# Scratch buffers and step timing of the query-rank and index-key norm work, the index-key projection chunking, the first decay step, and the place of the first attention query projection

A Trainium2 kernel in Tile, reviewed for correctness before it was run.

## The reference

~~~python
import math
import jax, jax.numpy as jnp
from jax import lax
import numpy as np
D_MODEL = 2048
BATCH = 1
SEQ = 512
DEPTH = 1
CHUNK = 64
EPS = 1e-6
A_HEADS = 8
A_HEAD_DIM = 128
A_WIDTH = A_HEADS * A_HEAD_DIM
B_HEADS = 8
B_HEAD_DIM = 128
B_WIDTH = B_HEADS * B_HEAD_DIM
Q_RANK = 512
KV_RANK = 256
IDX_HEADS = 16
IDX_DIM = 128
TOPK_MAX = 256
Q_BLOCK = 128
REL_BUCKETS = 32
REL_MAX_DIST = 128
SPLIT_SIZES = (A_WIDTH, A_WIDTH, A_WIDTH, A_WIDTH,
               Q_RANK, KV_RANK, IDX_DIM, IDX_HEADS, B_WIDTH,
               D_MODEL, D_MODEL)
SPLIT_POINTS = tuple(sum(SPLIT_SIZES[:i + 1]) for i in range(len(SPLIT_SIZES) - 1))
IN_WIDTH = sum(SPLIT_SIZES)
kernel_name = 'hgrn2_dsa_gated_hybrid_block'
F32 = jnp.float32
def rmsnorm(x, w):
    x32 = x.astype(F32)
    y = x32 * lax.rsqrt(jnp.mean(x32 * x32, axis=-1, keepdims=True) + EPS) * w.astype(F32)
    return y.astype(x.dtype)
def layernorm(x, w, b):
    x32 = x.astype(F32)
    mu = jnp.mean(x32, axis=-1, keepdims=True)
    var = jnp.mean(jnp.square(x32 - mu), axis=-1, keepdims=True)
    y = (x32 - mu) * lax.rsqrt(var + EPS) * w.astype(F32) + b.astype(F32)
    return y.astype(x.dtype)
def t5_bucket(rel):
    half = REL_BUCKETS // 2
    max_exact = half // 2
    base = jnp.where(rel > 0, half, 0)
    n = jnp.abs(rel)
    large = max_exact + (jnp.log(jnp.maximum(n, 1).astype(F32) / max_exact)
                         / math.log(REL_MAX_DIST / max_exact) * (half - max_exact)).astype(jnp.int32)
    large = jnp.minimum(large, half - 1)
    return base + jnp.where(n < max_exact, n, large)
def hgrn2_recurrence(q, k, log_f, v):
    b_, s_, h_, dk = q.shape
    dv = v.shape[-1]
    nc = s_ // CHUNK
    def to_chunks(t):
        return jnp.moveaxis(t.reshape(b_, nc, CHUNK, h_, t.shape[-1]), 1, 0)
    causal = jnp.tril(jnp.ones((CHUNK, CHUNK), bool))
    def step(state, inp):
        q_c, k_c, g_c, v_c = inp
        cum = jnp.cumsum(g_c, axis=1)
        inter = jnp.einsum('bthk,bhkv->bthv', q_c * jnp.exp(cum), state)
        diff = cum[:, :, None] - cum[:, None, :]
        decay = jnp.exp(jnp.where(causal[None, :, :, None, None], diff, -jnp.inf))
        scores = jnp.einsum('bthk,bshk,btshk->bhts', q_c, k_c, decay)
        intra = jnp.einsum('bhts,bshv->bthv', scores, v_c)
        last = cum[:, -1]
        new_state = (jnp.exp(last)[..., None] * state
                     + jnp.einsum('bshk,bshv->bhkv', k_c * jnp.exp(last[:, None] - cum), v_c))
        return new_state, inter + intra
    init = jnp.zeros((b_, h_, dk, dv), F32)
    _, out = lax.scan(step, init, (to_chunks(q), to_chunks(k), to_chunks(log_f), to_chunks(v)))
    return jnp.moveaxis(out, 0, 1).reshape(b_, s_, h_, dv)
def hgrn2_branch(a_q, a_f, a_i, a_g, lb, gnorm_w):
    b_, s_, _ = a_q.shape
    shp = (b_, s_, A_HEADS, A_HEAD_DIM)
    q = (jax.nn.silu(a_q.astype(F32)) * A_HEAD_DIM ** -0.5).reshape(shp)
    f = lb + (1.0 - lb) * jax.nn.sigmoid(a_f.astype(F32))
    k = (1.0 - f).reshape(shp)
    log_f = jnp.log(f).reshape(shp)
    v = a_i.astype(F32).reshape(shp)
    o = hgrn2_recurrence(q, k, log_f, v)
    o = rmsnorm(o, gnorm_w).reshape(b_, s_, A_WIDTH)
    return (o * jax.nn.silu(a_g.astype(F32))).astype(a_q.dtype)
def dsa_branch(c_q, c_kv, k_idx_raw, w_idx_raw, b_g, q_norm_w, kv_norm_w, w_uq, w_qidx,
               w_ukv, kidx_norm_w, kidx_norm_b, rel_bias, topk):
    b_, s_, _ = c_q.shape
    nb = s_ // Q_BLOCK
    cq = rmsnorm(c_q, q_norm_w)
    q = (cq @ w_uq).reshape(b_, s_, B_HEADS, B_HEAD_DIM)
    q_idx = (cq @ w_qidx).reshape(b_, s_, IDX_HEADS, IDX_DIM)
    kv = (rmsnorm(c_kv, kv_norm_w) @ w_ukv).reshape(b_, s_, B_HEADS, 2 * B_HEAD_DIM)
    k, v = kv[..., :B_HEAD_DIM], kv[..., B_HEAD_DIM:]
    k_idx = layernorm(k_idx_raw, kidx_norm_w, kidx_norm_b).astype(F32)
    w_idx = w_idx_raw.astype(F32) * (IDX_HEADS ** -0.5 * IDX_DIM ** -0.5)
    key_chunk = jnp.arange(s_) // CHUNK
    bias_table = rel_bias.astype(F32)
    def to_blocks(t):
        return jnp.moveaxis(t.reshape((b_, nb, Q_BLOCK) + t.shape[2:]), 1, 0)
    def attend_block(inp):
        q_blk, qi_blk, wi_blk, t0 = inp
        t_pos = t0 + jnp.arange(Q_BLOCK)
        rel_scores = jax.nn.relu(jnp.einsum('bthd,bsd->bths', qi_blk.astype(F32), k_idx))
        score = jnp.einsum('bths,bth->bts', rel_scores, wi_blk)
        visible = key_chunk[None, :] <= (t_pos // CHUNK)[:, None]
        score = jnp.where(visible[None], score, -jnp.inf)
        top_val, top_idx = lax.top_k(score, topk)
        valid = jnp.isfinite(top_val)
        k_sel = jax.vmap(lambda kk, ii: kk[ii])(k, top_idx)
        v_sel = jax.vmap(lambda vv, ii: vv[ii])(v, top_idx)
        logits = jnp.einsum('bthd,btkhd->bthk', q_blk, k_sel).astype(F32) * B_HEAD_DIM ** -0.5
        bias = jnp.moveaxis(bias_table[t5_bucket(top_idx - t_pos[None, :, None])], -1, 2)
        logits = jnp.where(valid[:, :, None, :], logits + bias, -jnp.inf)
        probs = jax.nn.softmax(logits, axis=-1).astype(v.dtype)
        return jnp.einsum('bthk,btkhd->bthd', probs, v_sel)
    out = lax.map(attend_block, (to_blocks(q), to_blocks(q_idx), to_blocks(w_idx),
                                 jnp.arange(nb, dtype=jnp.int32) * Q_BLOCK))
    out = jnp.moveaxis(out, 0, 1).reshape(b_, s_, B_WIDTH)
    return out * jax.nn.silu(b_g)
def setup_inputs(seed: int = 0) -> dict:
    key = jax.random.key(seed)
    ks = jax.random.split(key, 20)
    nrm = lambda k, shape, scale: jax.random.normal(k, shape, F32) * scale
    return {
        'x': nrm(ks[0], (BATCH, SEQ, D_MODEL), 1.0),
        'norm_w': 1.0 + nrm(ks[1], (DEPTH, D_MODEL), 0.02),
        'w_in': nrm(ks[2], (DEPTH, D_MODEL, IN_WIDTH), D_MODEL ** -0.5),
        'lb_table': nrm(ks[3], (DEPTH + 1, A_WIDTH), 0.1),
        'gnorm_a': 1.0 + nrm(ks[4], (DEPTH, A_HEAD_DIM), 0.02),
        'q_norm_w': 1.0 + nrm(ks[5], (DEPTH, Q_RANK), 0.02),
        'kv_norm_w': 1.0 + nrm(ks[6], (DEPTH, KV_RANK), 0.02),
        'w_uq': nrm(ks[7], (DEPTH, Q_RANK, B_WIDTH), Q_RANK ** -0.5),
        'w_qidx': nrm(ks[8], (DEPTH, Q_RANK, IDX_HEADS * IDX_DIM), Q_RANK ** -0.5),
        'w_ukv': nrm(ks[9], (DEPTH, KV_RANK, 2 * B_WIDTH), KV_RANK ** -0.5),
        'kidx_norm_w': 1.0 + nrm(ks[10], (DEPTH, IDX_DIM), 0.02),
        'kidx_norm_b': nrm(ks[11], (DEPTH, IDX_DIM), 0.02),
        'w_pa': nrm(ks[12], (DEPTH, A_WIDTH, D_MODEL), A_WIDTH ** -0.5),
        'w_pb': nrm(ks[13], (DEPTH, B_WIDTH, D_MODEL), B_WIDTH ** -0.5),
        'w_out': nrm(ks[14], (DEPTH, D_MODEL, D_MODEL), D_MODEL ** -0.5),
        'rel_bias': nrm(ks[15], (REL_BUCKETS, B_HEADS), 0.5),
        'final_norm_w': 1.0 + nrm(ks[16], (D_MODEL,), 0.02),
    }
def reference(x, norm_w, w_in, lb_table, gnorm_a, q_norm_w, kv_norm_w, w_uq, w_qidx, w_ukv,
              kidx_norm_w, kidx_norm_b, w_pa, w_pb, w_out, rel_bias, final_norm_w):
    s_ = x.shape[1]
    topk = min(TOPK_MAX, s_ // 4)
    lb_all = jnp.cumsum(jax.nn.softmax(lb_table.astype(F32), axis=0), axis=0)
    for layer in range(DEPTH):
        h = rmsnorm(x, norm_w[layer])
        proj = h @ w_in[layer]
        (a_q, a_f, a_i, a_g, c_q, c_kv, k_idx_raw, w_idx_raw, b_g, m_a, m_b) = jnp.split(
            proj, SPLIT_POINTS, axis=-1)
        y_a = hgrn2_branch(a_q, a_f, a_i, a_g, lb_all[layer], gnorm_a[layer])
        y_b = dsa_branch(c_q, c_kv, k_idx_raw, w_idx_raw, b_g, q_norm_w[layer], kv_norm_w[layer],
                         w_uq[layer], w_qidx[layer], w_ukv[layer], kidx_norm_w[layer],
                         kidx_norm_b[layer], rel_bias, topk)
        merged = (jax.nn.sigmoid(m_a) * (y_a @ w_pa[layer])
                  + jax.nn.sigmoid(m_b) * (y_b @ w_pb[layer]))
        x = x + merged @ w_out[layer]
    return rmsnorm(x, final_norm_w)
_drawn_inputs = setup_inputs
def setup_inputs(seed=0):
    import zlib
    import numpy as np
    out = dict(_drawn_inputs(seed))
    spreads = {}
    factors = {'norm_w': 4.827,
     'lb_table': 8.0,
     'gnorm_a': 8.0,
     'q_norm_w': 8.0,
     'kv_norm_w': 8.0,
     'kidx_norm_w': 8.0,
     'kidx_norm_b': 8.0,
     'rel_bias': 3.052,
     'final_norm_w': 2.902}
    for name, (base, spread) in spreads.items():
        noise = np.random.default_rng([zlib.crc32(name.encode()), seed]).standard_normal(out[name].shape)
        drawn = base * np.exp(spread * noise) if base else spread * noise
        out[name] = __import__('jax').numpy.asarray(drawn.astype(out[name].dtype))
    for name, factor in factors.items():
        out[name] = (out[name] * factor).astype(out[name].dtype)
    return out
~~~

## The kernel before

This version passed the check below.

Parts that the change does not touch are left out, as marked.

~~~python
import math
from collections import deque
from contextlib import ExitStack
from types import SimpleNamespace
import numpy as np
import concourse.bass as bass
import concourse.tile as tile
from concourse import mybir
from concourse._compat import with_exitstack
import concourse._compat as _compat
START_ORDER = """
        tu00 tu01 sq00 y00 tu02 sq01 y01 tu03 y02 xh00 y03 fh0 xl00 xh01 hh00 fl0 xh03 lh00 fh1 xl01
        hl00 add0 xh02 fl1 tu11 sq10 tu10 lh01 y11 hl01 sq11 y10 tu12 xl02 hh01 xh10 tu13 xh11 xl10
        hl10 fh2 hh10 xl11 hh11 y13 fh3 hl11 add1 xl03 lh10 y12 xh13 hh02 rt0 lh03 fl3 sq20 hh13
        lh11 fl2 sq21 lh02 hl03 hl13 xh12 add2 xl13 hl02 rt2 sq30 rc2 hh12 rc0 sc20 hh03 sc21 sq31
        hl12 tu21 xl12 tu23 add3 y21 rt3 tu20 rt1 lh13 rc3 rc1 y20 sc30 lh12 dg1 tu22 y23 sc31 tu30
        y22 tu31 xh21 y30 tu33 xh23 tu32 y31 xh30 sp1 dg0 hl21 xh20 y32 sp0 hl30 xl20 xh32 hh21 v0
        rr1 xl32 xh22 hl20 v1 wi0 hl32 y33 hh30 sy10 xh33 hh20 rr0 wh0 lh20 xl33 hh32 xl22 xh31 hl33
        sy01 zh10 lh33 wh1 sy00 hh23 lh22 xl31 zh00 lh32 xl21 zh01 hl23 wl0 hl22 hh31 wi1 lh31 xl23
        lh21 zl00 hl31 xl30 hh33 zl10 lh23 hh22 sy11 lh30 wl1 zh11 zl01 zl11 sy13 wi2 zh13 sy02 zh02
        zl02 sy12 sy03 zh12 v3 zl12 zh03 wi3 v2 zl13 zl03
"""
# ... lines 23 to 31 left out
FR = mybir.dt.float32r
AF = mybir.ActivationFunctionType
OP = mybir.AluOpType
PSUM = bass.MemoryType.PSUM
DRAM = bass.MemoryType.DRAM
U8 = mybir.dt.uint8
T, D = 512, 2048
NK = D // 128
H, HD = 8, 128
EPS = 1e-6
NEG = -1e30
GONE = -3e38
WCAP = 1024
STILL, MOVED, RANK = 16, 48, 16
EVEN = 0
MO = (0, 128, 384, 768)
@with_exitstack
def hybrid_block(ctx, tc, x, norm_w, w_in, lb_table, gnorm_a, q_norm_w, kv_norm_w, w_uq,
# ... lines 50 to 52 left out
    V, A, G, PE, SP = nc.vector, nc.scalar, nc.gpsimd, nc.tensor, nc.sync
# ... lines 54 to 56 left out
    const = ctx.enter_context(tc.tile_pool(name="const", bufs=1))
    wpool = ctx.enter_context(tc.tile_pool(name="weights", bufs=3))
    xpool = ctx.enter_context(tc.tile_pool(name="xt", bufs=1))
    mmp = ctx.enter_context(tc.tile_pool(name="mmp", bufs=4, space=PSUM))
    sdp = ctx.enter_context(tc.tile_pool(name="sdp", bufs=4, space=PSUM))
    dram = ctx.enter_context(tc.tile_pool(name="scratch", bufs=1, space=DRAM))
    ctx.enter_context(tc.manual_schedule())
    def bank(name):
        return sdp.tile([128, 512], F32, name=name, tag="sd")
    def split(hi, lo, src):
        A.activation(hi, src, AF.Copy)
        V.tensor_tensor(lo, src, hi.bitcast(F32), op=OP.subtract)
# ... lines 69 to 74 left out
    ones_r = const.tile([128, 128], FR, name="ones_r")
    ones = ones_r.bitcast(F32)
    cols = const.tile([128, 32], F32, name="cols")
# ... lines 78 to 80 left out
    lb = const.tile([128, H], F32, name="lb")
    oml = const.tile([128, H], F32, name="oml")
    widx = const.tile([128, 4, 16], F32, name="widx")
    const.tile([128, 16], F32, name="gap")
    c_qw, c_kvw, c_iw, c_ib, c_gw = cols[:, 16:20], cols[:, 20:22], cols[:, 22:23], cols[:, 23:24], cols[:, 24:25]
    ya_d = dram.tile([2, H, 128, T], F32, name="ya_d")
    yb_d = dram.tile([2, H, 128, T], F32, name="yb_d")
    t5_d = dram.tile([H, 384], F32, name="t5_d")
    gate_d = dram.tile([48, 128, T], F32, name="gate_d")
    bh_d = dram.tile([128, H * 384], F32, name="bh_d")
    m21_d = dram.tile([2, 128, 8, 256], F32, name="m21_d")
    ckv_d = dram.tile([2, 128, T], F32, name="ckv_d")
    cq_d = dram.tile([4, 128, T], F32, name="cq_d")
    kx_d = dram.tile([128, T], F32, name="kx_d")
    v_d = dram.tile([128, 4, 256], F32, name="v_d")
    qf_d = dram.tile([2, 4, 128, T], F32, name="qf_d")
    pools = {}
    def enter(name, side=None, space=None):
        cm = tc.tile_pool(name=name, bufs=1, side=side, reuse_waits="tile")
# ... lines 100 to 103 left out
    R = SimpleNamespace(load=0.0, chunk=0)
# ... lines 105 to 107 left out
    def load(i):
        parts, kc, n = specs[i][:3]
        t = wpool.tile([128, WCAP], F32, name="wr", bufs=2)
# ... lines 111 to 118 left out
    def weight_places(at):
        return [wpool.tile([128, WCAP + 64], FR, name=name)[:, at:at + WCAP] for name in ("wh", "wl")]
    def pair_sums(t, at):
        b = t.rearrange("p (q n) -> p q n", q=4)
        sv = R.g.tile([128, 4, 256], F32, name="sv", bufs=R.sv)
# ... lines 124 to 127 left out
        bh = R.g.tile([128, 3, 256], FR, name="bh", bufs=3)
        bl = R.g.tile([128, 3, 256], FR, name="bl", bufs=3)
# ... lines 130 to 191 left out
    def feat_job(src, col, ntile, nk, kc, rhs, evac, before=None, width=T, after=None, place=0,
# ... lines 193 to 197 left out
        def run():
            if before:
                before()
            ps = [mmp.tile([128, T], F32, name="acc")[:, 0:width] for _ in range(ntile)]
# ... lines 202 to 223 left out
    def x_places(name):
        two = xpool.tile([128, 8, T], FR, name=f"{name}2")
        return [xpool.tile([128, 4, T], FR, name=f"{name}{k}") for k in range(2)] + [two[:, 0:4, :], two[:, 4:8, :]]
    xh, xl = x_places("xh"), x_places("xl")
    def x_rhs(k):
        return xh[k // 4][:, k % 4, :], xl[k // 4][:, k % 4, :]
    def start():
# ... lines 231 to 233 left out
        ident = p0.tile([128, 128], F32, name="ident")
        A.dma_start(ident, c_ident)
        HF = D // 2
        nw = p0.tile([128, 128], F32, name="nw")[0:16, :]
        wc = p0.tile([128, 16], F32, name="wc")
        xs = [R.x.tile([128, 2048 + 64 * (t == EVEN)], F32, name=f"x{t}", tag=f"s{t}") for t in range(4)]
        xs = [[x[:, 0:HF], x[:, HF:D]] for x in xs]
        R.ys = [R.x.tile([128, 2048], F32, name=f"y{g}", tag=f"s{4 + g}").rearrange(
            "p (t j n) -> p t j n", t=4, j=4) for g in range(4)]
        sq = p0.tile([128, HF], mybir.dt.bfloat16, name="sq")
        st = p0.tile([128, 4, 4], F32, name="st")
        rows = p0.tile([128, 128], F32, name="rows")
        diag = p0.tile([128, 128], F32, name="diag")
        G.memset(rows, 1.0)
        G.tensor_copy(ones_r, rows)
        wh = [p0.tile([128, 4, 272], FR, name=f"fh{i}") for i in range(4)]
        wl = [p0.tile([128, 4, 272], FR, name=f"fl{i}") for i in range(4)]
# ... lines 251 to 255 left out
        def load_w(i):
            raw[i] = p0.tile([128, 4, 272], F32, name=f"fr{i}")
# ... lines 258 to 270 left out
        warm = mmp.tile([128, T], F32, name="acc")
# ... lines 272 to 280 left out
        v = hg[0, "v"] = R.v0.tile([128, 4, 256], F32, name="hv")
# ... lines 282 to 314 left out
        def low(t, g):
            V.tensor_tensor(xl[g][:, :, tokens(t)], y_of(t, g), xh[g][:, :, tokens(t)].bitcast(F32), op=OP.subtract)
        def fh(g):
            A.activation(wh[g], raw[g], AF.Copy)
        def fl(g):
            V.tensor_tensor(wl[g], raw[g], wh[g].bitcast(F32), op=OP.subtract)
        def product(t, g, xp, wp):
            if t not in accs:
                accs[t], done[t] = mmp.tile([128, T], F32, name="acc"), 0
# ... lines 324 to 333 left out
        def dg(t):
            spreads[t] = diag, p0.tile([128, 128], F32, name=f"rrow{t}", tag=("rrow", "nw")[t]), None
            V.tensor_scalar(spreads[t][0], ident, factor(t, 3), None, op0=OP.mult)
        def sp(t):
            spreads[t] = *spreads[t][:2], bank("pt")
            PE.matmul(spreads[t][2][:, 0:128], ones, spreads[t][0], start=True, stop=True)
        def rr(t):
            V.tensor_copy(spreads[t][1], spreads[t][2][:, 0:128])
# ... lines 342 to 349 left out
        def weights_low(i):
            t, hi, lo = split_weights[i]
            V.tensor_tensor(lo, t, hi.bitcast(F32), op=OP.subtract)
            halves[i] = tuple(a.rearrange("p (k n) -> p k n", k=specs[i][1]) for a in (hi, lo))
            issued[1] = i + 1
            load_ahead()
# ... lines 356 to 375 left out
    def open_branches():
# ... lines 377 to 379 left out
        R.M = R.s.tile([128, 1280], F32, name="M")
        R.ckh = R.s.tile([128, 2, T], FR, name="ckh")
        R.ckl = R.s.tile([128, 2, T], FR, name="ckl")
        R.ident = R.s.tile([128, 128], F32, name="ident")
        R.levels = R.s.tile([128, 6, 32], U8, name="levels")
        SP.dma_start(R.ident, c_ident)
        lev = R.q.tile([128, 6, 32], F32, name="lev", tag="bf")
# ... lines 387 to 389 left out
        R.ckv = R.i.tile([128, 2, T], F32, name="ckv")
        for p in (3, 2):
            for n in "fkq":
                hg[p, n] = place(p, [128, 2, T], F32, "h" + n, "h" + n)
        lanes["hgrn"].append(early_gen())
    def t5_gen():
        rb = R.i.tile([128, H], F32, name="rb")
        rbs = [R.i.tile([128, H], FR, name=f"rb{i}") for i in "hl"]
        oh = R.i.tile([128, 384], FR, name="oh")
        tl = R.i.tile([H, 384], F32, name="tl")
        far = R.i.tile([H, 1], F32, name="far")
        G.memset(rb, 0.0)
        SP.dma_start(rb[0:32], rel_bias)
        raw = R.i.tile([128, 384], F32, name="nt", bufs=2)
        SP.dma_start(raw, c_buckets)
        yield
        yield
        A.activation(oh, raw, AF.Copy)
        split(*rbs, rb)
        yield
        ps = bank("t5")
        for i, r in enumerate(rbs):
            mm(ps[:H, :384], r, oh, i == 0, i == 1)
        V.tensor_copy(far, ps[:H, 0:1])
        V.tensor_scalar(tl, ps[:H, :384], far, None, op0=OP.subtract)
        late[1].append(lambda: SP.dma_start(t5_d, tl))
        for _ in range(4):
# ... lines 417 to 421 left out
    def lb_gen():
        mx = R.i.tile([128, H], F32, name="mx")
# ... lines 424 to 433 left out
    def kx_evac(c, ps):
        t = R.i.tile([128, T], F32, name="kx")
        A.activation(t, ps, AF.Copy)
        late[1].append(lambda: SP.dma_start(kx_d, t))
    def ckv_evac(c, ps):
        t = R.i.tile([128, T], F32, name=f"ck{c}")
        A.activation(t, ps, AF.Copy)
        late[1].append(lambda: SP.dma_start(ckv_d[c], t))
    def rstd_row(ps, width, r=None):
        r = R.i.tile([128, T], F32, name="rr") if r is None else r
        A.activation(r, ps, AF.Ln, bias=eps, scale=1.0 / width)
        A.activation(r, r, AF.Exp, scale=-0.5)
        return r
    def chunk(*ks):
        yield
        while R.chunk not in ks:
            yield
    def spare(i):
        return R.g.tile([128, 2, 256], F32, name=f"c{i}").rearrange("p a b -> p (a b)")
    def row_sums(sh, sl):
        ps = bank("ns")
        mm(ps, ones_r, sh, True, False)
        mm(ps, ones_r, sl, False, True)
        return ps
    def q_squares():
        raw = [R.cqh[:, j, :].bitcast(F32) for j in range(4)]
        for j in range(4):
            SP.dma_start(raw[j], cq_d[j])
        for j in (0, 2):
            yield from chunk(2 + j // 2)
            s = [spare(j), spare(j + 1)]
            for i in range(2):
                A.activation(s[i], raw[j + i], AF.Square)
            if j == 0:
                V.tensor_add(R.rq, *s)
            else:
                V.tensor_add(s[0], *s)
                V.tensor_add(R.rq, R.rq, s[0])
        yield from chunk(0)
        split(R.cql[:, 0, :], R.cql[:, 1, :], R.rq)
        yield
        ps = row_sums(R.cql[:, 0, :], R.cql[:, 1, :])
        for _ in range(2):
            yield
        rstd_row(ps, 512, R.rq)
    def kidx_gen():
        t, parts = R.rq, (R.cqh[:, 2, :], R.cql[:, 2, :])
        SP.dma_start(t, kx_d)
        yield
        yield from chunk(2)
        split(*parts, t)
        yield
        ps = row_sums(*parts)
        yield
        yield from chunk(0)
        V.scalar_tensor_tensor(t, ps, -1.0 / 128, t, op0=OP.mult, op1=OP.add)
        yield from chunk(2)
        s = spare(3)
        A.activation(s, t, AF.Square)
        split(*parts, s)
        yield
        ps = row_sums(*parts)
        yield
        yield from chunk(0)
        A.activation(ps, ps, AF.Ln, bias=eps, scale=1.0 / 128)
        A.activation(ps, ps, AF.Exp, scale=-0.5)
        yield from chunk(1)
        V.scalar_tensor_tensor(t, t, c_iw, ps, op0=OP.mult, op1=OP.mult)
        V.tensor_scalar(t, t, c_ib, None, op0=OP.add)
        yield from chunk(2)
        split(R.kih, R.kil, t)
        yield
    def q_rows():
        for j in range(4):
            yield from chunk(2)
            t = spare(0)
            V.scalar_tensor_tensor(t, R.cqh[:, j, :].bitcast(F32), c_qw[:, j:j + 1], R.rq, op0=OP.mult, op1=OP.mult)
            A.activation(R.cqh[:, j, :], t, AF.Copy)
            yield from chunk(3)
            V.tensor_tensor(R.cql[:, j, :], t, R.cqh[:, j, :].bitcast(F32), op=OP.subtract)
        yield
    def norm_gen(raw, n, w, hi, lo):
        ss = []
        for j in range(n):
            ss.append(R.i.tile([128, T], F32, name="nsq", bufs=2))
            A.activation(ss[j], raw[:, j, :], AF.Square)
            if j:
                V.tensor_add(ss[j], ss[j - 1], ss[j])
        yield
        sh = R.i.tile([128, T], FR, name="sumh")
        sl = R.i.tile([128, T], FR, name="suml")
# ... lines 525 to 527 left out
        ps = bank("ns")
        mm(ps, ones_r, sh, True, False)
        mm(ps, ones_r, sl, False, True)
        r = rstd_row(ps, n * 128)
        yield
        for j in range(n):
            t = R.i.tile([128, T], F32, name="nt", bufs=2)
            V.scalar_tensor_tensor(t, raw[:, j, :], w[:, j:j + 1], r, op0=OP.mult, op1=OP.mult)
            A.activation(hi[:, j, :], t, AF.Copy)
            yield
            V.tensor_tensor(lo[:, j, :], t, hi[:, j, :].bitcast(F32), op=OP.subtract)
            yield
    IDX_SCALE = 16 ** -0.5 * 128 ** -0.5
    waiting = []
    def qidx_evac(h0):
        def evac(c, ps):
            qh = R.q.tile([128, 384], FR, name="qih", bufs=3)
            ql = R.q.tile([128, 384], FR, name="qil", bufs=3)
# ... lines 546 to 548 left out
            waiting.append(idx_gen(h0 + c, qh, ql))
        return evac
    def idx_gen(h, qh, ql):
        place = {b: bank("sc")[:, 0:b * 128 + 128] for b in (3, 2, 1)}
        for b in (3, 2, 1):
            s = slice(b * 128 - 128, b * 128)
            n = slice(0, b * 128 + 128)
            mm3(place[b], qh[:, s], ql[:, s], R.kih[:, n], R.kil[:, n], True, True)
        r = R.q.tile([128, 1280], F32, name="relu", bufs=2)
        for b in (3, 2, 1):
            m = slice(MO[b], MO[b] + b * 128 + 128)
            A.activation(r[:, m], place[b], AF.Relu, scale=IDX_SCALE)
        for b in (3, 2, 1):
            m = slice(MO[b], MO[b] + b * 128 + 128)
# ... lines 563 to 568 left out
    def top_gen():
# ... lines 570 to 573 left out
        for b in (1, 2, 3):
            m = R.M[:, MO[b]:MO[b] + b * 128 + 128]
            for i in range(16):
                while credit <= 0:
                    yield
                    credit += 2.9 - R.load - 0.3 * bool(lanes["norm"])
                credit -= 0.4 + 0.27 * (b + 1)
                m8 = R.s.tile([128, 8], F32, name="m8", bufs=2)
# ... lines 582 to 585 left out
    def place(p, shape, dtype, name, tag):
        if p == 1 or tag not in ("hf", "hk", "hq"):
            return R.h.tile(shape, dtype, name=name, tag=tag)
        return R.i.tile(shape, dtype, name=name, tag=f"{tag}{p or 3}")
    def ai_job(p, early=False):
        at = len(specs)
        c0 = 2048 + p * 256
        for k in range(0, NK, 4):
            specs.append(([(0, 256, w_in[k * 128:(k + 4) * 128, c0:c0 + 256])], 4, 256, MOVED))
        def run():
            ps = [mmp.tile([128, T], F32, name="acc") for _ in range(2)]
            for i in range(4):
                low_parts = (prep if early else high_parts)(at + i)
                wh, wl = halves.pop(at + i)
                for k in range(4):
                    kk = i * 4 + k
                    rh, rl = x_rhs(kk)
                    for t in range(4):
                        s = slice(t * 128, t * 128 + 128)
                        mm3(ps[t // 2][:, (t % 2) * 256:(t % 2) * 256 + 256], rh[:, s], rl[:, s],
                            wh[:, k, :], wl[:, k, :], kk == 0 and t % 2 == 0, kk == NK - 1)
                    if k % 2 == 1:
                        pump()
                    if k == 1 and low_parts:
                        low_parts()
            if early:
                for i in range(2):
                    t = R.g.tile([128, 2, 256], F32, name=f"c{i}")
# ... lines 614 to 616 left out
            v = hg[p, "v"] = R.v.tile([128, 4, 256], F32, name="hv", bufs=2)
# ... lines 618 to 620 left out
    def af_evac(p):
        def evac(c, ps):
            if c == 0:
                hg[p, "f"] = place(p, [128, 2, T], F32, "hf", "hf")
                hg[p, "k"] = place(p, [128, 2, T], F32, "hk", "hk")
            A.activation(hg[p, "f"][:, c, :], ps, AF.Sigmoid)
            forget(p, c)
        return evac
    def forget(p, c):
        f, k, h = hg[p, "f"][:, c, :], hg[p, "k"][:, c, :], 2 * p + c
# ... lines 631 to 648 left out
    def aq_evac(p):
        def evac(c, ps):
            if c == 0:
                hg[p, "q"] = place(p, [128, 2, T], F32, "hq", "hq")
            q = hg[p, "q"][:, c, :]
            A.activation(q, ps, AF.Sigmoid)
            V.scalar_tensor_tensor(q, ps, 128 ** -0.5, q, op0=OP.mult, op1=OP.mult)
            if c == 1:
                lanes["hgrn"].append(hgrn_gen(p))
        return evac
    def hgrn_gen(p):
        f, k, q = (hg[p, n] for n in "fkq")
        near = R.h.tile([128, 8, 32], F32, name="hnear")
        G.memset(near, 0.0)
        if p == 1:
            hg[p, "v"] = R.v.tile([128, 4, 256], F32, name="hv", bufs=2)
            SP.dma_start(hg[p, "v"], v_d)
        qf, kf, tot = (a.rearrange("p c t -> p (c t)") for a in (q, k, f))
        R.load = 2.4
        yield
        qs = R.h.tile([128, 1024], F32, name="hqs", tag="hg")
        ks = kf
        def late_half(a, l):
# ... lines 672 to 675 left out
        def scores(l, ps, qf, kf):
            m = 1 << l >> 1
            if l < 6:
                w = 16 if l else 32
                for n in range(8):
                    for h in range(0, 128, 32):
                        s = n * 128 + h
                        mm(ps[h:h + 32, n * w:n * w + w], kf[:, s:s + 32], late_half(qf[:, s:s + 32], l), True, True)
                return
            for n in range(0, 8, 2):
                for h in range(0, 128, 2 * m):
                    for i in range(0, m, 32):
                        for odd in (0, 1):
# ... lines 689 to 691 left out
                            mm(ps[o:o + 32, n // 2 * m:n // 2 * m + m], kf[:, j:j + 32],
                               qf[:, s + m:s + 2 * m], True, True)
        def decay(l):
            if l == 0:
# ... lines 696 to 712 left out
        def total_of(tot, l):
            nb = 512 >> (l - 1)
            tv = tot.rearrange("p (n a) -> p n a", a=2)
            nt = R.h.tile([128, nb], F32, name=f"tot{l}", tag=f"tot{l % 2}")
            V.tensor_tensor(nt, tv[:, :, 0], tv[:, :, 1], op=OP.mult)
            return nt
        def keep(l):
# ... lines 720 to 722 left out
            if l == 2:
                out = R.h.tile([128, 1024], F32, name="hks", tag="hS")
# ... lines 725 to 730 left out
            out = R.h.tile([128, 512], F32, name="hks", tag="hkd")
            A.activation(out.rearrange("p (n m) -> p n m", m=half), kv[:, :, 0, :], AF.Copy)
            return out
        for l in range(8):
            R.load = (1.2, 2.7, 1.2, 2.7, 1.2, 2.7, 2.4, 1.8)[l]
            if l % 2 == 0:
                if l:
                    tot, ks = after, keep(l)
                decay(l)
                if l == 6:
                    S = R.h.tile([128, 8, 128], F32, name="hS")
# ... lines 742 to 771 left out
        tot = after
        R.load = 0.0
        kd = R.h.tile([128, 2, 3, 128], F32, name="hkd")
        for c in range(2):
# ... lines 776 to 781 left out
        gate = R.h.tile([128, 2, T], F32, name="hg")
        SP.dma_start(gate, gate_d[2 * p:2 * p + 2].rearrange("f p t -> p f t"))
        yield
        while (p, "v") not in hg:
            yield
        R.load = 1.4
        v = hg[p, "v"]
        st = R.h.tile([128, 2, 3, 128], F32, name="hst")
        for c in range(2):
            pp = bank("hp")
            for j in range(3):
                mm(pp[:, j * 128:(j + 1) * 128], kd[:, c, j, :], v[:, j, c * 128:(c + 1) * 128],
                   j == 0, True)
            A.activation(st[:, c, 0, :], pp[:, 0:128], AF.Copy)
            for j in (1, 2):
# ... lines 797 to 799 left out
        yield
        sq = place(p, [128, 2, T], F32, "hk", "hk")
        zs = []
        o = place(p, [128, 2, T], F32, "ho", "hf")
        for c in range(2):
            po = bank("ho")
            for j in range(4):
                sl = slice(j * 128, (j + 1) * 128)
                mm(po[:, sl], v[:, j, c * 128:(c + 1) * 128], S[:, 4 * c + j, :], j == 0, j == 0)
                if j:
                    mm(po[:, sl], st[:, c, j - 1, :], q[:, c, sl], False, True)
            A.activation(o[:, c], po, AF.Copy)
            A.activation(sq[:, c], po, AF.Square)
# ... lines 813 to 842 left out
    def uq_evac(p):
        def evac(c, ps):
            if c == 0:
                at_[p, "q"] = [R.a.tile([128, 2, T], FR, name=f"aq{i}") for i in range(2)]
# ... lines 847 to 850 left out
    def ukv_job(p):
        at = len(specs)
        specs.append(([(0, 512, w_ukv[0:256, p * 512:(p + 1) * 512])], 2, 512))
        def run():
# ... lines 855 to 857 left out
            kt = at_[p, "k"] = [R.a.tile([128, 2, T], FR, name=f"ak{i}") for i in range(2)]
            v = at_[p, "v"] = [R.a.tile([128, 4, 256], FR, name=f"av{i}") for i in range(2)]
            for c in range(2):
                ps = mmp.tile([128, T], F32, name="acc")
# ... lines 862 to 866 left out
            for t2 in range(2):
                ps = mmp.tile([128, T], F32, name="acc")
# ... lines 869 to 879 left out
    def att_bias(h):
        bh = R.a.tile([128, 256], F32, name="bh")
        SP.dma_start(bh, bass.AP(tensor=bh_d.tensor, offset=bh_d.offset + h * 384 + 127,
                                 ap=[[H * 384 - 1, 128], [1, 256]]))
        at_[h, "g"] = R.a.tile([128, T], F32, name="ag", bufs=2)
        SP.dma_start(at_[h, "g"], gate_d[8 + h])
        MB = R.a.tile([128, 4, 256], F32, name="MB")
# ... lines 887 to 893 left out
    def att_scores(p, c, MB):
# ... lines 895 to 900 left out
        P = R.a.tile([128, 1280], F32, name="P")
        mx = R.a.tile([128, 6], F32, name="mx", bufs=2)
        sm = R.a.tile([128, 4], F32, name="sm", bufs=2)
# ... lines 904 to 926 left out
    PT_AT = (0, 512, 1024, 896)
    def att_turn(blocks):
        bk = [bank("tA"), bank("tB"), bank("tC")]
        hi = R.a.tile([128, 1280], FR, name="PT")
# ... lines 931 to 935 left out
        lo = R.a.tile([128, 1280], FR, name="P")
# ... lines 937 to 940 left out
    def att_values(p, c, PT):
# ... lines 942 to 950 left out
        if p < 3:
            hl = [R.a.tile([128, T], FR, name=f"ay{i}") for i in range(2)]
# ... lines 953 to 957 left out
    def att_gen(p):
# ... lines 959 to 968 left out
        P = yield from att_scores(p, 0, MB)
        MB, add = att_bias(2 * p + 1)
        for two in ((3, 2), (0, 1)):
            for b in two:
                add(b)
            yield
        yield from rest(1)
        PT = att_turn(P)
        yield from rest(2)
        att_values(p, 0, PT)
        P = yield from att_scores(p, 1, MB)
        yield from rest(3)
        PT = att_turn(P)
        yield from rest(2)
        att_values(p, 1, PT)
        yield
    def open_norms():
        R.c = enter("ranks", side="right")
        R.cqh = R.c.tile([128, 4, T], FR, name="cqh")
        R.cql = R.c.tile([128, 4, T], FR, name="cql")
        R.r = enter("raws", side="right")
        R.kih = R.r.tile([128, T], FR, name="kih")
        R.kil = R.r.tile([128, T], FR, name="kil")
        R.rq = R.r.tile([128, T], F32, name="rq")
        R.i = enter("norms", side="right")
    def open_pairs():
# ... lines 995 to 1000 left out
        R.g.tile([128, STILL], F32, name="gap")
        R.sv, R.at = 2, STILL
    xs_h, xs_l = [], []
    def sums_place(k):
        t = R.x.tile([128, 2048 + 64 * (k == EVEN)], FR, name=f"s{k}")
# ... lines 1006 to 1013 left out
    def pair_gen():
        for g, y in enumerate(R.ys):
            d = R.i.tile([128, 2, 4, 256], F32, name="sv", bufs=2)
            a11, a21, a12, a22 = (y[:, t:t + 2].rearrange("p t (k i) n -> p t k i n", i=2)[:, :, :, i, :]
                                  for i in (0, 1) for t in (0, 2))
            q = [d[:, :, i, :].rearrange("p k (t n) -> p t k n", t=2) for i in range(4)]
            V.tensor_tensor(q[0], a21, a22, op=OP.subtract)
            V.tensor_tensor(q[2], a11, a21, op=OP.subtract)
            V.tensor_tensor(q[1], q[0], a11, op=OP.subtract)
            V.tensor_tensor(q[3], q[1], a12, op=OP.add)
            yield
            for i in range(2):
                hi, hi4, lo, lo4 = sums_place(2 * g + i)
                df = d[:, i].rearrange("p q n -> p (q n)")
                split(hi, lo, df[:, 0:768] if hi4 is not None else df)
                if hi4 is not None:
                    split(hi4, lo4, df[:, 768:])
# ... lines 1031 to 1038 left out
    PRODUCTS = ((0, 0), (2, 1), (5, 4), (4, 5), (3, 3), (1, 6), (6, 2))
    def pair_specs(src, cols, ks, even=-1):
        for k in ks:
            parts = [(i * 256, i * 256 + 256, src[k * 256:(k + 1) * 256, c:c + 256]) for i, c in enumerate(cols)]
            if cols[1] == cols[0] + 256:
                parts = [(0, 512, src[k * 256:(k + 1) * 256, cols[0]:cols[0] + 512])]
            specs.append((parts, 2, 512, "pair", k == even))
    def pair_unit(at, n, rhs, evac, tokens_out=False, ahead={}):
        pools7 = [(mmp, "acc"), (sdp, "sd")] * 3 + [(mmp, "acc")]
        ps = [pool.tile([128, 2, 256], F32, name="pp", tag=tag) for pool, tag in pools7]
        for k in range(n):
# ... lines 1050 to 1058 left out
            if k == n - 1:
                evac(ps)
            R.chunk = k
            pump()
            if k in ahead:
                ahead[k]()
    def pair_job(src, cols, n, rhs, evac):
        at = len(specs)
        pair_specs(src, cols, range(n))
        jobs.append(lambda: pair_unit(at, n, rhs, evac))
    def pair_evac(dst, fn):
        def evac(ps):
            p1, p2, p6, p7, p5, p3, p4 = ps
            c11, c12, c21, c22 = (R.g.tile([128, 2, 256], F32, name=f"c{i}") for i in range(4))
# ... lines 1073 to 1075 left out
            V.tensor_tensor(c21, p7, c12, op=OP.add)
            V.tensor_tensor(c12, p5, c12, op=OP.subtract)
            V.tensor_tensor(c22, p5, c21, op=OP.subtract)
            V.tensor_tensor(c12, p3, c12, op=OP.add)
            V.tensor_tensor(c21, p4, c21, op=OP.add)
            for c, f, t in ((c12, 0, 0), (c22, 0, 256), (c11, 1, 0), (c21, 1, 256)):
# ... lines 1082 to 1085 left out
                late[1].append(store)
        return evac
    def gate_pair(j):
        fn = AF.Silu if j < 16 else AF.Sigmoid
        pair_job(w_in, [GATE_COL[j], GATE_COL[j] + 256], NK // 2, x_pair,
                 pair_evac([gate_d[j:j + 2], gate_d[j + 2:j + 4]], [fn, fn]))
    GATE_COL = [3072 + j * 128 for j in range(8)] + [5008 + j * 128 for j in range(8)]
    GATE_COL += [6032 + j * 128 for j in range(32)]
    def gate_job(j0, after):
        def evac(c, ps):
            g = R.u.tile([128, T], F32, name="gs", bufs=4)
            A.activation(g, ps, AF.Sigmoid)
            late[1].append(lambda: SP.dma_start(gate_d[j0 + c], g))
        feat_job(w_in, GATE_COL[j0], 4, NK, 2, x_rhs, evac, after=after)
    jobs.append(lambda: enter("top", side="right").tile([128, 8], F32, name="gap"))
    jobs.append(start)
    jobs.append(open_norms)
    lane = lambda name, gen: jobs.append(lambda: lanes[name].append(gen()))
    c_rhs = lambda k: (R.cqh[:, k, :], R.cql[:, k, :])
    lane("misc", lb_gen)
    lane("misc", pair_gen)
    feat_job(w_in, 4608, 2, NK, 4, x_rhs, ckv_evac)
    feat_job(w_in, 4864, 1, NK, 4, x_rhs, kx_evac)
    ai_job(1, early=True)
    pair_job(w_in, [4096, 4352], NK // 2, x_pair, pair_evac([cq_d[0:2], cq_d[2:4]], [None, None]))
    for gen in (kidx_gen, q_squares, q_rows):
        lane("norm", gen)
    for j in range(0, 44, 4):
        for p in (2, 3) if j == 16 else ():
            pair_job(w_in, [p * 256, 1024 + p * 256], NK // 2, x_pair,
                     pair_evac([qf_d[i, 2 * p - 4:2 * p - 2] for i in range(2)], [AF.Silu, AF.Sigmoid]))
        gate_pair(j)
# ... lines 1118 to 1124 left out
    for p in range(8):
        feat_job(w_qidx, p * 256, 2, 4, 4, lambda k: (R.cqh[:, k, 128:], R.cql[:, k, 128:]),
                 qidx_evac(2 * p), width=384)
    def end_index():
# ... lines 1129 to 1136 left out
    def open_att():
# ... lines 1138 to 1145 left out
        R.a = enter("att")
        for n in ("aq0", "av0", "av1", "ak0", "aq1", "ak1"):
            R.a.tile([128, 2, T] if n[1] != "v" else [128, 4, 256], FR, name=n)
        for c, ps in enumerate(held):
            uq_evac(0)(c, ps)
    def af_aq(p):
        feat_job(w_in, 1024 + p * 256, 2, NK, 4, x_rhs, af_evac(p), late_lows=True)
        feat_job(w_in, p * 256, 2, NK, 4, x_rhs, aq_evac(p), late_lows=True)
    def uq_job(p, evac):
        feat_job(w_uq, p * 256, 2, 4, 4, c_rhs, evac, place=RANK)
    def uqkv(p):
        uq_job(p, uq_evac(p))
        ukv_job(p)
    jobs.append(end_index)
    lane("top", top_gen)
    ai_job(3)
    ai_job(2)
    af_aq(0)
    af_aq(1)
    held = []
    uq_job(0, lambda c, ps: held.append(ps))
    jobs.append(open_att)
    ukv_job(0)
    def load_y(y, src, h0, h1):
        for h in range(h0, h1, 2):
            for i in range(2):
# ... lines 1172 to 1174 left out
    def take_x(y, g):
        for i, a in enumerate(("xh", "xl")):
            n = 4 if g < 2 else 8
            t = xpool.tile([128, n, T], FR, name=f"y{a[1]}", tag=f"{a}{g}")
# ... lines 1179 to 1189 left out
    def y_rhs(name):
        return lambda k: tuple(y[k // 4][:, k % 4, :] for y in getattr(R, name))
    uqkv(1)
    jobs.append(lambda: load_y(R.yb, yb_d, 0, 2))
    mh, ml, mg = [], [], {}
    def load_gates(i, j0):
        for j in range(i + j0, i + j0 + 2):
            mg[j] = R.u.tile([128, T], F32, name="mg", bufs=6)
            SP.dma_start(mg[j], gate_d[j])
    def pa_evac(j0):
        def evac(c, ps):
            g = mg.pop(16 + j0 + c)
            V.tensor_tensor(g, ps, g, op=OP.mult)
            late[1].append(lambda: SP.dma_start(gate_d[16 + j0 + c], g))
        return evac
    def open_merge():
        drain("att")
# ... lines 1207 to 1216 left out
        R.g = enter("pairs", side="right")
        R.sv, R.at = 1, MOVED
        load_gates(32, 0)
        load_gates(16, 0)
    ms = []
    def merge_pair(k, u0, u1):
        mh, ml = (R.m.tile([128, 3, 256], FR, name=f"m{i}{k}") for i in "hl")
        last = [R.u.tile([128, 256], FR, name=f"m21{i}") for i in "hl"]
        pool, tag = (xpool, ("xh0", "xh1", "xl0", "xl1")[k]) if k < 4 else (R.s2, f"so{k}")
        sums = pool.tile([128, 2, 4, 256], FR, name=f"so{k}", tag=tag)
        a11, a21, a12, a22 = (u[:, j:j + 256] for u in (u0, u1) for j in (0, 256))
        two = u1.rearrange("p (a t) -> p a t", a=2)
        d = R.v0.tile([128, 4, 256], F32, name="hv")
        yield
        V.tensor_tensor(d[:, 0, :], a21, a22, op=OP.subtract)
        V.tensor_tensor(d[:, 2, :], a11, a21, op=OP.subtract)
        V.tensor_tensor(d[:, 1, :], d[:, 0, :], a11, op=OP.subtract)
        V.tensor_tensor(d[:, 3, :], d[:, 1, :], a12, op=OP.add)
        A.activation(mh[:, 0, :], a11, AF.Copy)
# ... lines 1236 to 1238 left out
        A.activation(sums[:, 0], d, AF.Copy)
        V.tensor_tensor(ml[:, 0, :], a11, mh[:, 0, :].bitcast(F32), op=OP.subtract)
        V.tensor_tensor(ml[:, 1:3, :], two, mh[:, 1:3, :].bitcast(F32), op=OP.subtract)
        V.tensor_tensor(last[1], a21, last[0].bitcast(F32), op=OP.subtract)
        for i in range(2):
            late[1].append(lambda i=i: SP.dma_start(m21_d[i, :, k, :], last[i].bitcast(F32)))
        yield
        V.tensor_tensor(sums[:, 1], d, sums[:, 0].bitcast(F32), op=OP.subtract)
        ms.append([[b[:, i, :] for i in range(3)] + [sums[:, n, i, :] for i in range(4)]
                   for n, b in enumerate((mh, ml))])
        yield
    def pb_evac(j0):
        us = []
        def evac(c, ps):
            j = j0 + c
            g, u = mg.pop(32 + j), mg.pop(16 + j)
# ... lines 1255 to 1257 left out
            if c:
                lanes["misc"].append(merge_pair(j0 // 2, *us))
        return evac
    jobs.append(lambda: load_gates(16, 0))
    for j in range(0, NK, 2):
        if j + 2 < NK:
            jobs.append(lambda j=j: load_gates(16, j + 2))
        feat_job(w_pa, j * 128, 2, H, 4, y_rhs("ya"), pa_evac(j), often=True)
        if j in (4, 8):
            uqkv(j // 4 + 1)
        if j in (6, 10):
            jobs.append(lambda h=j // 2 - 1: load_y(R.yb, yb_d, h, h + 2))
    jobs.append(open_merge)
    for j in range(0, NK, 2):
        feat_job(w_pb, j * 128, 2, H, 4, y_rhs("yb"), pb_evac(j))
        if j + 2 < NK:
            jobs.append(lambda j=j: (load_gates(32, j + 2), load_gates(16, j + 2)))
    def out_job():
        at = len(specs)
        HALF = NK // 4
# ... lines 1278 to 1280 left out
        def run():
            two = [xpool.tile([128, 2, D], F32, name=f"o{t}", tag=tag) for t, tag in enumerate(("xh2", "xl2"))]
# ... lines 1283 to 1287 left out
            def block_evac(c0):
                def evac(ps):
                    p1, p2, p6, p7, p5, p3, p4 = ps
                    c = R.v0.tile([128, 4, 256], F32, name="hv")
                    c12, c11 = c[:, 0:2, :], c[:, 2:4, :]
                    c22 = R.g.tile([128, 544], F32, name="u3")[:, :512].rearrange("p (f n) -> p f n", f=2)
                    c21 = R.g.tile([128, 512], F32, name="u4").rearrange("p (f n) -> p f n", f=2)
# ... lines 1295 to 1301 left out
                    V.tensor_tensor(c22, p7, c11, op=OP.add)
                    V.tensor_tensor(c11, p5, c11, op=OP.subtract)
                    V.tensor_tensor(c21, p5, c22, op=OP.subtract)
                    V.tensor_tensor(c11, p3, c11, op=OP.add)
                    onto(0, 0, c11)
# ... lines 1307 to 1318 left out
            a21 = [R.o.tile([128, 4, 256], FR, name=f"a21{i}") for i in range(2)]
            ss = R.o.tile([128, 4, 4], F32, name="ss")
            r = R.o.tile([128, 4], F32, name="rfin")
# ... lines 1322 to 1325 left out
            def load_fw():
                fw.append(R.s2.tile([128, D], F32, name="fw", tag="so5"))
                SP.dma_start(fw[0], final_norm_w[None, :].to_broadcast([128, D]))
            kept, wraw = [], []
            def load_kept(i):
                t = xpool.tile([128, 2, WCAP], F32, name="wraw", tag="xh0")
# ... lines 1332 to 1335 left out
            def split_kept(i):
                pool, tag = (xpool, ("xh1", "xl0", "xl1")[i]) if i < 3 else (R.s2, "so4")
                both = pool.tile([128, 2, WCAP], FR, name="wk", tag=tag)
# ... lines 1339 to 1341 left out
            def rest(t):
                o = os[t][:, 0:1536]
                junk = R.o.tile([128, 1536], mybir.dt.bfloat16, name="junk")
# ... lines 1345 to 1372 left out
            ps = [pool.tile([128, T], F32, name="acc", tag=tag)
                  for pool, tag in ((sdp, "sd"), (mmp, "acc"), (sdp, "sd"), (mmp, "acc"), (sdp, "sd"))]
            ps[3:] = [p[:, 0:256] for p in ps[3:]]
            def residual(t, n, acc, i):
                o = os[t][:, n]
                raw = R.o.tile([128, 512], F32, name="last")[:, 0:n.stop - n.start]
                junk = R.o.tile([128, 512], mybir.dt.bfloat16, name="junk2")[:, 0:n.stop - n.start]
# ... lines 1380 to 1430 left out
_INS = ['x', 'norm_w', 'w_in', 'lb_table', 'gnorm_a', 'q_norm_w', 'kv_norm_w', 'w_uq', 'w_qidx',
        'w_ukv', 'kidx_norm_w', 'kidx_norm_b', 'w_pa', 'w_pb', 'w_out', 'rel_bias', 'final_norm_w']
_OUTS = [((1, 512, 2048), 'float32')]
def kernel(**inputs):
# ... lines 1435 to 1440 left out
    for name, a in given:
        a = np.ascontiguousarray(a)
        arrays[f"in_{name}_dram"] = a
        args.append(nc.dram_tensor(f"in_{name}_dram", a.shape, mybir.dt.from_np(a.dtype),
                                   kind="ExternalInput").ap())
    for i, (shape, dtype) in enumerate(_OUTS):
        dt = mybir.dt.from_np(np.dtype(dtype))
        args.append(nc.dram_tensor(f"out_{i}_dram", shape, dt, kind="ExternalOutput").ap())
# ... lines 1449 to 1453 left out
~~~

## The change

The norm work that runs between the chunks of the paired gate products now takes its scratch from the two-slot `sv` buffer of the weight sums instead of the `c{i}` output tiles. It handles two 512-column query-rank rows per step, so the query-rank rows finish in two units instead of four. The index-key projection loads its weights in two chunks of eight k-tiles, with one more pump in each chunk. The recurrence generator drops its idle first step, and the first query projection runs after the attention pool is opened, so its accumulators are no longer held across that point.

~~~diff
--- before.py
+++ after.py
@@ -447,35 +447,34 @@
     def chunk(*ks):
         yield
         while R.chunk not in ks:
             yield
-    def spare(i):
-        return R.g.tile([128, 2, 256], F32, name=f"c{i}").rearrange("p a b -> p (a b)")
+    def spare():
+        return R.g.tile([128, 4, 256], F32, name="sv", bufs=R.sv).rearrange("p (j a) b -> p j (a b)", j=2)
     def row_sums(sh, sl):
         ps = bank("ns")
         mm(ps, ones_r, sh, True, False)
         mm(ps, ones_r, sl, False, True)
         return ps
     def q_squares():
-        raw = [R.cqh[:, j, :].bitcast(F32) for j in range(4)]
+        raw = R.cqh.bitcast(F32)
         for j in range(4):
-            SP.dma_start(raw[j], cq_d[j])
+            SP.dma_start(raw[:, j, :], cq_d[j])
         for j in (0, 2):
             yield from chunk(2 + j // 2)
-            s = [spare(j), spare(j + 1)]
-            for i in range(2):
-                A.activation(s[i], raw[j + i], AF.Square)
+            s = spare()
+            A.activation(s, raw[:, j:j + 2, :], AF.Square)
             if j == 0:
-                V.tensor_add(R.rq, *s)
+                V.tensor_add(R.rq, s[:, 0, :], s[:, 1, :])
             else:
-                V.tensor_add(s[0], *s)
-                V.tensor_add(R.rq, R.rq, s[0])
+                V.tensor_add(s[:, 0, :], s[:, 0, :], s[:, 1, :])
+                V.tensor_add(R.rq, R.rq, s[:, 0, :])
+        yield from chunk(2)
+        split(R.cql[:, 0, :], R.cql[:, 1, :], R.rq)
+        yield
+        ps = row_sums(R.cql[:, 0, :], R.cql[:, 1, :])
+        yield
         yield from chunk(0)
-        split(R.cql[:, 0, :], R.cql[:, 1, :], R.rq)
-        yield
-        ps = row_sums(R.cql[:, 0, :], R.cql[:, 1, :])
-        for _ in range(2):
-            yield
         rstd_row(ps, 512, R.rq)
     def kidx_gen():
         t, parts = R.rq, (R.cqh[:, 2, :], R.cql[:, 2, :])
         SP.dma_start(t, kx_d)
@@ -487,9 +486,9 @@
         yield
         yield from chunk(0)
         V.scalar_tensor_tensor(t, ps, -1.0 / 128, t, op0=OP.mult, op1=OP.add)
         yield from chunk(2)
-        s = spare(3)
+        s = spare()[:, 0, :]
         A.activation(s, t, AF.Square)
         split(*parts, s)
         yield
         ps = row_sums(*parts)
@@ -503,15 +502,17 @@
         yield from chunk(2)
         split(R.kih, R.kil, t)
         yield
     def q_rows():
-        for j in range(4):
+        for j in (0, 2):
             yield from chunk(2)
-            t = spare(0)
-            V.scalar_tensor_tensor(t, R.cqh[:, j, :].bitcast(F32), c_qw[:, j:j + 1], R.rq, op0=OP.mult, op1=OP.mult)
-            A.activation(R.cqh[:, j, :], t, AF.Copy)
+            t, hi = spare(), R.cqh[:, j:j + 2, :]
+            for i in range(2):
+                V.scalar_tensor_tensor(t[:, i, :], hi[:, i, :].bitcast(F32), c_qw[:, j + i:j + i + 1], R.rq,
+                                       op0=OP.mult, op1=OP.mult)
+            A.activation(hi, t, AF.Copy)
             yield from chunk(3)
-            V.tensor_tensor(R.cql[:, j, :], t, R.cqh[:, j, :].bitcast(F32), op=OP.subtract)
+            V.tensor_tensor(R.cql[:, j:j + 2, :], t, hi.bitcast(F32), op=OP.subtract)
         yield
     def norm_gen(raw, n, w, hi, lo):
         ss = []
         for j in range(n):
@@ -663,10 +664,8 @@
         if p == 1:
             hg[p, "v"] = R.v.tile([128, 4, 256], F32, name="hv", bufs=2)
             SP.dma_start(hg[p, "v"], v_d)
         qf, kf, tot = (a.rearrange("p c t -> p (c t)") for a in (q, k, f))
-        R.load = 2.4
-        yield
         qs = R.h.tile([128, 1024], F32, name="hqs", tag="hg")
         ks = kf
         def late_half(a, l):
             if l == 0:
@@ -1104,9 +1103,9 @@
     c_rhs = lambda k: (R.cqh[:, k, :], R.cql[:, k, :])
     lane("misc", lb_gen)
     lane("misc", pair_gen)
     feat_job(w_in, 4608, 2, NK, 4, x_rhs, ckv_evac)
-    feat_job(w_in, 4864, 1, NK, 4, x_rhs, kx_evac)
+    feat_job(w_in, 4864, 1, NK, 8, x_rhs, kx_evac, often=True)
     ai_job(1, early=True)
     pair_job(w_in, [4096, 4352], NK // 2, x_pair, pair_evac([cq_d[0:2], cq_d[2:4]], [None, None]))
     for gen in (kidx_gen, q_squares, q_rows):
         lane("norm", gen)
@@ -1145,28 +1144,23 @@
         leave("norms")
         R.a = enter("att")
         for n in ("aq0", "av0", "av1", "ak0", "aq1", "ak1"):
             R.a.tile([128, 2, T] if n[1] != "v" else [128, 4, 256], FR, name=n)
-        for c, ps in enumerate(held):
-            uq_evac(0)(c, ps)
     def af_aq(p):
         feat_job(w_in, 1024 + p * 256, 2, NK, 4, x_rhs, af_evac(p), late_lows=True)
         feat_job(w_in, p * 256, 2, NK, 4, x_rhs, aq_evac(p), late_lows=True)
-    def uq_job(p, evac):
-        feat_job(w_uq, p * 256, 2, 4, 4, c_rhs, evac, place=RANK)
     def uqkv(p):
-        uq_job(p, uq_evac(p))
+        feat_job(w_uq, p * 256, 2, 4, 4, c_rhs, uq_evac(p), place=RANK,
+                 before=None)
         ukv_job(p)
     jobs.append(end_index)
     lane("top", top_gen)
     ai_job(3)
     ai_job(2)
     af_aq(0)
     af_aq(1)
-    held = []
-    uq_job(0, lambda c, ps: held.append(ps))
     jobs.append(open_att)
-    ukv_job(0)
+    uqkv(0)
     def load_y(y, src, h0, h1):
         for h in range(h0, h1, 2):
             for i in range(2):
                 SP.dma_start(y[i][h // 4][:, h % 4:h % 4 + 2, :].bitcast(F32),
~~~

## The check

The check is the build for the chip, then a run in the instruction-level simulator with its race detector on. The run must end, and the outputs must be finite and agree with the reference within bounds. The ways it can end:

A. it passes
B. a data race: two accesses to the same memory (SBUF, PSUM or DRAM) that nothing orders, a PSUM bank conflict among them
C. a semaphore race: a wait that different increments can meet, or an increment or clear that is not ordered with a wait and can change what the wait sees
D. deadlock or hang: instructions wait on each other for ever, whether the build finds the cycle, the simulator stops, or the run times out
E. NaN or inf turns up in an output or on the way
F. wrong values: finite, but they differ from the reference by more than the check allows
G. a read of memory that was never written or still holds another tile's data, or an access out of bounds
H. the build refuses the kernel: no space, an operand or instruction that the hardware rules do not allow, or a check of the builder such as low-precision accumulation
I. the chip stops the program with an error

## The review, before the run

**`sv` slots (the largest change).** `spare()` draws from tag `sv` in `R.g` with `bufs=R.sv`. That is 2 after `open_pairs`, and `open_merge` sets it to 1 only much later.
- The tile is `[128, 4, 256]`, the shape `pair_sums` asks for, so the slot does not grow.
- In `q_squares` and `kidx_gen` the tile is written and fully read within one step, so it is never live across a pump.
- In `q_rows` it lives from the chunk 2 pump to the chunk 3 pump, where `V.tensor_tensor(R.cql[:, j:j + 2, :], t, hi.bitcast(F32), ...)` reads it last. With one weight chunk per loop trip, one `pair_sums` falls in between.
- Slot count: sums in 0, spare in 1, next sums in 0, spare's last read, next sums in a free slot.
- The merge phase sets `R.sv = 1` for its pairs pool. If its pair products use the same `pair_sums`, at most one sums tile is live at a time, so the other slot is free for the spare.
- Two sums tiles live together between those pumps could deadlock at build. The hidden body of `pair_unit` is the only doubt.

**PSUM banks.** `pair_unit` takes four `acc` tiles and three `sd` tiles, which leaves one of the four `sd` banks.
- `q_squares` now calls `row_sums` at the chunk 3 pump and reads `ps` at chunk 0 of the next unit. It therefore holds that last bank over the boundary.
- Three banks plus one is four. The next unit's three reuse those evacuated by `evac(ps)` at `k == n - 1`.
- `kidx_gen` already used this pattern (`chunk(2)`, split, `yield`, `row_sums`, `yield`, `chunk(0)`) and passed. The visible generators in the other lanes at this stage, `lb_gen` and `pair_gen`, show no bank use.

**Order in the norm lane.** Counting the first gate pair as unit 1, `kidx_gen` ends in unit 3 and squares run in unit 4. The split and row sums fall in unit 5, and `rstd_row` at chunk 0 of unit 6. `q_rows` then uses chunks 2 and 3 of units 6 and 7. There are 13 units (11 gate pairs and 2 `qf` pairs), so it ends with room to spare. `R.rq` is written at chunk 0 and read at chunk 2.

**Shapes and values.** `rearrange("p (j a) b -> p j (a b)", j=2)` gives `[128, 2, 512]`, matching `raw[:, j:j + 2, :]`, `hi` and the `cql` slice. The weight column is `c_qw[:, j + i:j + i + 1]`, with j + i from 0 to 3. The sums of squares add in the same order as before. `kidx_gen` writes and reads only row 0 of its spare, so no unwritten half is read. All operands start at partition 0, so the quadrant hazard in the Trainium skill's "VectorE: DVE Perf Modes" does not arise.

**Index-key projection.** 8 × 128 columns is 1024, exactly `WCAP`, and 16 k-tiles give two chunks. `often=True` is already used by the `w_pa` jobs. `pair_gen` must finish before the `cq` pair job. As far as that rests on pumps, plausible forms of `often` give at least the former four. The weights pre-split in `start` appear to be the first two `ckv` specs, whose numbers do not move.

**First query projection.** Specs keep their order (uq, then ukv), so weight loading is unchanged. `uqkv(0)` is now the same path as `uqkv(1)`. `R.cqh` and `R.cql` must outlive `open_att`, since later pairs read them. `before=None` is the default. Nothing shown still uses `held` or `uq_job`.

**Removed `yield` in `hgrn_gen`.** This place deserves the least trust. `qs` (tag `hg`) is now written in the generator's first step, perhaps in the pump where the previous generator ended. If a deferred store in `late[1]` still had to read a tile of tag `hg`, the slot might not come free in time and the build could fail. The visible user of `hg` is `gate`, an input loaded from `gate_d`. The recurrence's output tile `o` is placed under `hf`. The tail is hidden, so a small risk remains. `near` is ordered after its memset by ordinary dependency tracking, and `R.load` only paces `top_gen`.

Chances: A 0.79, B 0.02, C 0.01, D 0.07, E 0.01, F 0.03, G 0.03, H 0.04, I 0.00.
Forecast: A

## The result

The version passed the check. It also gave the right result on a Trainium2 chip.

## An earlier try

An earlier version of this change deadlocked:

~~~text
DeadlockException: Deadlock detected!
Tile ho_11350 (needed by I-11359, InstActivation from kernel.py::810) is waiting for a slot of tag 'hf' of pool 'hgrn' (bufs=1); all of that tag's slots are held by hf_11202.
Tile wr_11422 (needed by I-11423, InstDMACopy from kernel.py::113) is waiting for a slot of tag 'wr' (without tag= or offset=, a tile's tag is its name) of pool 'weights' (bufs=2); all of that tag's slots are held by wr_11317, wr_11374.
If the tiles on a line above must be live at the same time, raise bufs= for their tag or give some of them another tag.
  line 1444, in kernel: with tile.TileContext(nc) as tc:
~~~

From that version to this one:

~~~diff
--- before.py
+++ after.py
@@ -1152,19 +1152,18 @@
         feat_job(w_uq, p * 256, 2, 4, 4, c_rhs, uq_evac(p), place=RANK,
                  before=None)
         ukv_job(p)
     jobs.append(end_index)
     lane("top", top_gen)
     ai_job(3)
     ai_job(2)
     af_aq(0)
     af_aq(1)
-    af_aq(1)
     jobs.append(open_att)
     uqkv(0)
     def load_y(y, src, h0, h1):
         for h in range(h0, h1, 2):
             for i in range(2):
                 SP.dma_start(y[i][h // 4][:, h % 4:h % 4 + 2, :].bitcast(F32),
                              src[i, h:h + 2].rearrange("h p t -> p h t"))
     R.ya, R.yb = ([[], []] for _ in range(2))
     def take_x(y, g):
~~~

## Why

**What the earlier try decides.** The earlier version held every part of this change and differed by one extra line, a second `af_aq(1)`. It deadlocked, and with that line deleted the version passes. The scratch, bank and timing edits therefore do not deadlock without it.

**How the extra line locks.**
- `place` sends only `p == 1` to tag `hf` of `R.h`, for two kinds of tile in the printed code: `hf` in `af_evac(1)`, and `ho` in `o = place(p, [128, 2, T], F32, "ho", "hf")`. The tag has one slot.
- With one `af_aq(1)`, every read of `hf` in the printed lines comes from `forget` or from the one `hgrn_gen(1)`. Those reads precede the first write of `ho` in code order, so the slot comes free.
- A second `af_aq(1)` writes another `hf` and queues another `hgrn_gen(1)` in the same lane.
- In code order the holder `hf_11202` comes first, then `ho_11350` with its writer I-11359. By inference, the second generator's reads of the held tile come after that.
- So `ho` waits for a slot whose last reads are issued after `ho` itself, in the generator queued behind it.
- The `wr` line looks like a consequence. `wr_11317` lies before I-11359, and `wr_11374` and `wr_11422` after it. Their splits appear to stand behind the stuck ScalarE instruction.

**`sv` scratch.** `R.sv` is 2 in this phase. In `q_squares` and `kidx_gen` the tile is written and read within one step. In `q_rows` it lives from chunk 2 to chunk 3, ending at `V.tensor_tensor(R.cql[:, j:j + 2, :], t, hi.bitcast(F32), op=OP.subtract)`. One slot is then left for the weight sums of the trip between. With one slot, or a life of `t` that reaches past the next `spare()`, the sums could wait for a slot freed only by a later instruction (not run).

**The fourth `sd` bank.** A pair unit takes three `sd` tiles of four. `q_squares` holds the last one from `ps = row_sums(...)` until `rstd_row(ps, 512, R.rq)` after `yield from chunk(0)`. The next unit's three can use the banks that `evac(ps)` has released. `kidx_gen` already held a bank over the same boundary in the version before. A second such holder there would leave too few banks (not run).

**Values.** The two-row forms pair each row with its own column, `c_qw[:, j + i:j + i + 1]`. The squares are added in the old order. Generators of the `norm` lane are taken to run one after another; `rstd_row` then finishes `R.rq` before `q_rows` multiplies by it. Using `j` alone for the column would scale two of the four rank tiles by the wrong weights (not run).

**First query projection.** `uq_evac(0)` allocates from `R.a`, and `R.a = enter("att")` runs in `open_att`. The order `jobs.append(open_att)` then `uqkv(0)` supplies it. Swapped, the allocation would find no pool (not run).

**`hgrn_gen` without its first `yield`.** `qs` may take tag `hg` one step sooner. The pass shows that this slot came free in time.

**Not settled.** The bodies of `pair_unit` and `feat_job` are partly left out and that of `pump` wholly, so the exact margins of slots and pumps cannot be counted. No run isolates the scratch change, the two-chunk load or the removed `yield`.

## On a chip

The chip run shown gave the right result, so it covers what a simulator pass leaves open for that run's data and timing. One run does not prove every timing: the PSUM page of the Trainium skill says that bank collisions are not arbitrated, so safety still rests on the ordering that Tile emits. Nothing shown gives speed or repeated runs.

## The review in hindsight

The forecast was right. The steps that carried it were the counts: two `sv` slots against one sums tile plus one spare, and "Three banks plus one is four" backed by the earlier `kidx_gen` pattern. Closing the `q_rows` lifetime at its last reader mattered most, because that is the only spare tile that crosses a pump.

One point was left uncounted, though the version under review did not change it. The review gave 0.07 to deadlock and tied it to the `sv` slots and to tag `hg`. It named tag `hf`, where the earlier try locked, as the place of `o`, but did not count the tiles of that tag. `place(p, [128, 2, T], F32, "ho", "hf")` shows that pair 1 puts its input and its output in one slot, so the number of `af_aq(1)` jobs is a slot condition. The diff edits the lines directly after `af_aq(1)`, which stands there once, as in the version before.

The remark that "plausible forms of `often` give at least the former four" pumps is a guess about hidden code; the pass does not show how many there were. Naming the removed `yield` as the place of least trust was reasonable. It proved safe, and no run singles it out.

## What to carry to other kernels

When a job list is edited, count how often each job is queued and follow each single-slot tag through it. A job queued twice can place a second input tile in a slot that an output of the first pass must take, and the build then finds a deadlock far from the edited line. In a deadlock report, order the tiles by number and compare the tag's allocation sites before suspecting the larger edits.
